# A change to a kernel

A Trainium2 kernel in raw Bass. Each change is traced through the code before it is run; then its result is given, and at the end why.

## The inputs

From the reference program:

~~~python
D_MODEL = 1024
BATCH = 1
SEQ = 512
DEPTH = 1
CHUNK = 64
Q_BLOCK = 128
SB_HEADS = 8
SB_HEAD_DIM = 64
SB_WIDTH = SB_HEADS * SB_HEAD_DIM
RET_HEADS = 4
RET_KEY_DIM = 128
RET_VALUE_DIM = 128
RET_QK_WIDTH = RET_HEADS * RET_KEY_DIM
RET_V_WIDTH = RET_HEADS * RET_VALUE_DIM
D_FF = 4 * D_MODEL
RMS_EPS = 1e-6
GN_EPS = 1e-5
ROPE_BASE = 10000.0
SPLIT_SIZES = (SB_WIDTH, SB_WIDTH, SB_WIDTH,
               RET_QK_WIDTH, RET_QK_WIDTH, RET_V_WIDTH, RET_V_WIDTH,
               D_MODEL, D_MODEL)
SPLIT_POINTS = tuple(int(p) for p in np.cumsum(SPLIT_SIZES)[:-1])
W_IN_COLS = int(sum(SPLIT_SIZES))
kernel_name = "sandwich_macaron_stickbreak_retention_hybrid"
_drawn_inputs = setup_inputs
def setup_inputs(seed: int = 0) -> dict:
    key = jax.random.key(seed)
    ks = jax.random.split(key, 20)
    def dense(k, fan_in, fan_out):
        return jax.random.normal(k, (DEPTH, fan_in, fan_out), jnp.float32) * fan_in ** -0.5
    def gain(k):
        return 1.0 + 0.02 * jax.random.normal(k, (DEPTH, D_MODEL), jnp.float32)
    return {
        "x": jax.random.normal(ks[0], (BATCH, SEQ, D_MODEL), jnp.float32),
        "g_ffn1_pre": gain(ks[1]),
        "g_ffn1_post": gain(ks[2]),
        "w_ffn1_gate": dense(ks[3], D_MODEL, D_FF),
        "w_ffn1_up": dense(ks[4], D_MODEL, D_FF),
        "w_ffn1_down": dense(ks[5], D_FF, D_MODEL),
        "g_mix_pre": gain(ks[6]),
        "w_in": dense(ks[7], D_MODEL, W_IN_COLS),
        "w_proj_sb": dense(ks[8], SB_WIDTH, D_MODEL),
        "w_proj_ret": dense(ks[9], RET_V_WIDTH, D_MODEL),
        "w_out": dense(ks[10], D_MODEL, D_MODEL),
        "g_mix_post": gain(ks[11]),
        "g_ffn2_pre": gain(ks[12]),
        "g_ffn2_post": gain(ks[13]),
        "w_ffn2_gate": dense(ks[14], D_MODEL, D_FF),
        "w_ffn2_up": dense(ks[15], D_MODEL, D_FF),
        "w_ffn2_down": dense(ks[16], D_FF, D_MODEL),
    }
def setup_inputs(seed=0):
    import zlib
    import numpy as np
    out = dict(_drawn_inputs(seed))
    spreads = {}
    factors = {'g_ffn1_pre': 2.904,
     'g_ffn1_post': 4.391,
     'g_mix_post': 11.022,
     'g_ffn2_pre': 19.849,
     'g_ffn2_post': 33.831}
    for name, (base, spread) in spreads.items():
        noise = np.random.default_rng([zlib.crc32(name.encode()), seed]).standard_normal(out[name].shape)
        drawn = base * np.exp(spread * noise) if base else spread * noise
        out[name] = __import__('jax').numpy.asarray(drawn.astype(out[name].dtype))
    for name, factor in factors.items():
        out[name] = (out[name] * factor).astype(out[name].dtype)
    return out
~~~

## The kernel

This version passes the check below. Parts that the changes do not touch are left out, as marked.

~~~python
from contextlib import ExitStack
import numpy as np
import concourse.bass as bass
from concourse import mybir
ALU = mybir.AluOpType
ACT = mybir.ActivationFunctionType
F32 = mybir.dt.float32
F32R = mybir.dt.float32r
P = 128
T = 512
D = 1024
KD = D // P
TT = T // P
FF = 4096
NF = FF // P
SBH, SBD = 8, 64
RH, RD = 4, 128
PAIRS = SBH * SBD // P
RMS_EPS, GN_EPS = 1e-6, 1e-5
ARENA = 212832
UNIT = KD * P
SLOTS = 4
AHEAD = 2
HALF = T // 2
KH = KD // 2
PRODUCTS = 7
NG = NF // 2
PE_ORDER = (1, 2, 6, 7, 5, 4, 3)
SPLIT_ORDER = (1, 2, 7, 6, 5, 4, 3)
DOWN_ORDER = (1, 7, 6, 4, 5, 2, 3)
DOWN_UNITS = 8
CHUNKS = 4
LEFT = 3
PLACE = {7: 0, 5: 1, 4: 2, 3: 3, 1: 4, 2: 5, 6: 6}
RAW11, RAW21, RAW12, RAW22 = range(4)
FIRST_SPLITS = ((RAW11, 0, UNIT), (RAW21, 0, UNIT // 2), (RAW21, UNIT // 2, UNIT // 2), (RAW12, 0, UNIT // 2),
                (RAW12, UNIT // 2, UNIT // 2), (RAW22, 0, UNIT // 2), (RAW22, UNIT // 2, UNIT // 2))
FIRST_FREE = {1: 5, 2: 5, 6: 6}
def made(p, m):
    return p * PRODUCTS + PE_ORDER.index(m) + 1
def splits(p, m):
    return p * PRODUCTS + SPLIT_ORDER.index(m) + 1
U_UP1 = 0
U_DOWN1 = U_UP1 + PRODUCTS * NG
U_V = U_DOWN1 + PRODUCTS * DOWN_UNITS
U_HEADS = U_V + 8
U_MERGE = U_HEADS + 5 * PAIRS
U_OUT = U_MERGE + 4 * KD
U_UP2 = U_OUT + KD
U_DOWN2 = U_UP2 + PRODUCTS * NG
U_END = U_DOWN2 + PRODUCTS * DOWN_UNITS
def raw_turn(u):
    return (u // SLOTS - (PRODUCTS - SLOTS) * NG // SLOTS * ((u >= U_DOWN1) + (u >= U_DOWN2))
            - 9 * ((u >= U_V) + (u >= U_END)))
C_QSB, C_KSB, C_VSB, C_QR, C_KR, C_VR, C_GR, C_GATE_SB, C_GATE_RET = 0, 4, 8, 12, 16, 20, 24, 28, 36
IDENT, EPS, MEAN, NEG_TRI, NEG_ONES = 0, 128, 130, 258, 386
# ... lines 57 to 62 stand in the diff
    c[:, IDENT:IDENT + P] = np.eye(P)
    c[:, MEAN:MEAN + P] = 1.0 / RD
    c[:, NEG_TRI:NEG_TRI + P] = np.where(p[:, None] >= p[None, :], -1.0, 0.0)
    c[:, NEG_ONES:NEG_ONES + P] = -1.0
    c[:, EPS] = RMS_EPS
    c[:, EPS + 1] = GN_EPS
    log_gamma = np.log(1.0 - 2.0 ** (-5.0 - np.arange(RH)))
    lag = np.arange(T)[None, :] - p[:, None]
    decay = np.where(lag[:, None] >= 0, np.exp(np.maximum(lag, 0)[:, None] * log_gamma[None, :, None]), 0.0)
    decay = (decay * RD ** -0.5).astype(np.float32)
    half = RD // 2
    inv = (np.float32(10000.0) ** (-np.arange(half, dtype=np.float32) / np.float32(half))).astype(np.float32)
    ang = (np.arange(T, dtype=np.float32)[None, :] * inv[:, None]).astype(np.float32)
    cos, sin = np.cos(ang.astype(np.float64)), np.sin(ang.astype(np.float64))
    rope = np.stack([np.concatenate([cos, cos]), np.concatenate([sin, -sin])], 1).astype(np.float32)
    return c, decay, rope
FILLS = [("q", 0), ("k", 0)]
for _p in range(PAIRS):
    FILLS += [("qr", _p), ("kr", _p)] + ([("q", _p + 1), ("k", _p + 1)] if _p + 1 < PAIRS else []) + [("g", _p)]
FILL_COL = {"q": C_QSB, "k": C_KSB, "qr": C_QR, "kr": C_KR, "g": C_GR}
SHARE = (15, 13, 11, 9, 6)
def schedule_heads():
    steps = []
    for p in range(PAIRS):
        steps += [[(p, 0, b), (p, 1, b)] for b in reversed(range(TT))]
        steps += [[(p, 2, b), (p, 2, b - 1)] for b in range(TT - 1, 0, -2)]
    fill = [("mm", f, k) for f in range(len(FILLS)) for k in range(KD)]
    fill += [("gate", j, k) for j in range(2) for k in range(KD)]
    per_pair = 12
    gn_at = {3: "a", 5: "d", 7: "e", 8: "g", 9: "f"}
    groups = []
    for n in range(per_pair * PAIRS + 12):
        step, half = n // 2, n % 2
        group = []
        if half == 0:
            if 1 <= step <= len(steps) and steps[step - 1][0][1] < 2:
                group += [("s", tile) for tile in steps[step - 1]]
            if step < len(steps):
                group += [("z", tile) for tile in steps[step]]
            if 2 <= step < len(steps) + 2:
                group += [("o", tile) for tile in steps[step - 2]]
        elif step < len(steps) and steps[step][0][1] < 2:
            group += [("split", tile) for tile in steps[step]]
        p, r = n // per_pair, n % per_pair
        if r == 11 and p < PAIRS:
            group.append(("sb_out", p))
        if p >= 1 and r in gn_at:
            group.append(("gn_" + gn_at[r], p - 1))
        groups.append(group)
    share = [SHARE[b] for b in reversed(range(TT))] + [SHARE[TT]] * (len(steps) // PAIRS - TT)
    dealt = [0]
    for n in range(len(groups)):
        dealt.append(dealt[-1] + share[n // 2 % len(share)])
    lead, last = 2 * KD + 4, per_pair * PAIRS - 6
    need = (len(FILLS) - 1) * KD
    events, at = fill[:lead], lead
    for n, group in enumerate(groups):
        events += group
        if n < last:
            upto = lead + (need - lead) * dealt[n + 1] // dealt[last]
        elif n < last + 2:
            upto = need + KD // 2 * (n + 1 - last)
        else:
            upto = need + KD + (len(fill) - need - KD) * (n - 1 - last) // (len(groups) - last - 2)
        events += fill[at:upto]
        at = upto
    return events
def chain_first(events):
    ordered, held = [], []
    split_ahead = False
    for ev in events:
        if ev[0] == "z" and ev[1][1] < 2:
            split_ahead = True
        if split_ahead and ev[0] in ("mm", "gate"):
            held.append(ev)
            continue
        ordered.append(ev)
        if ev[0] == "split" and ev[1][1] == 1:
            ordered += held
            held, split_ahead = [], False
    return ordered
def build(nc, x, gains, w_gate1, w_up1, w_down1, w_in, w_proj_sb, w_proj_ret, w_out,
          w_gate2, w_up2, w_down2, const, decay_t, rope_t, x_mid, out):
    with ExitStack() as ctx:
        base = -(-nc.sbuf_base // 32) * 32
        ctx.enter_context(nc.sbuf_tensor("arena", [P, ARENA // 4], F32))
        top = [0]
        def place(name, shape, dt=F32, at=None):
            size = -(-int(np.prod(shape[1:])) * 4 // 32) * 32
            off = top[0] if at is None else at
            if at is None:
                top[0] += size
            assert off + size <= ARENA, (name, off + size)
            return nc.alloc_sbuf_tensor_at(name, shape, dt, offset=base + off), off + size
        small_at = ARENA - 5 * 32 - 8 * P - CONST_BYTES
        cst, e = place("cst", [P, CONST_COLS], at=small_at)
        ssq, e = place("ssq", [P, 2 * TT], at=e)
        std, e = place("std", [P, 2 * TT], at=e)
        rstd, e = place("rstd", [P, 2 * TT], at=e)
        v_sum, e = place("v_sum", [P, TT, RH], at=e)
        tri, e = place("tri", [P, 2 * P], F32R, at=e)
        x_tok, _ = place("x_tok", [P, TT, D])
        h_at = top[0]
# ... lines 166 to 180 stand in the diff
        s4_hi, e = place("s4_hi", [P, KH, HALF], F32R, at=e)
        s4, _ = place("s4", [P, KH, HALF], at=e)
        s4_lo, e = place("s4_lo", [P, KH, HALF], F32R, at=e)
        assert e == h_at
        a1_hi, e = place("a1_hi", [P, KD, HALF], F32R, at=h_at)
        a1_lo, e = place("a1_lo", [P, KD, HALF], F32R, at=e)
        s1_hi, e = place("s1_hi", [P, KH, HALF], F32R, at=e)
        s1, _ = place("s1", [P, KH, HALF], at=e)
        s1_lo, e = place("s1_lo", [P, KH, HALF], F32R, at=e)
        s2_hi, e = place("s2_hi", [P, KH, HALF], F32R, at=e)
        s2, _ = place("s2", [P, KH, HALF], at=e)
        s2_lo, e = place("s2_lo", [P, KH, HALF], F32R, at=e)
        s3_hi, e = place("s3_hi", [P, KH, HALF], F32R, at=ea)
        s3, _ = place("s3", [P, KH, HALF], at=e)
        s3_lo, e = place("s3_lo", [P, KH, HALF], F32R, at=e)
        a1, e1 = place("a1", [P, KD, HALF], at=e)
        m7_c, _ = place("m7_c", [P, T], at=e)
        m1_c, e = place("m1_c", [P, T], at=e1)
        u2_c, e = place("u2_c", [P, T], at=e)
        assert e <= small_at
        d_sum, e = place("d_sum", [P, DOWN_UNITS, UNIT], at=h_at)
        d_m1_raw = [place(f"d_m1_raw{i}", [P, UNIT], at=at)[0] for i, at in
# ... lines 203 to 214 stand in the diff
        xn_m, e = place("xn_m", [P, 2, D], at=e)
        assert e <= small_at
        g_m, e = place("g_m", [P, 2, D], at=act_at + 2 * NG * HALF * 4)
        junk_m, e = place("junk_m", [P, D], at=e)
        quarter = NG * HALF * 4
        g_f, e = place("g_f", [P, 2, D], at=act_at + 4096)
        b22_hi, e = place("b22_hi", [P, UNIT], F32R, at=e)
        a21_hi, e = place("a21_hi", [P, KH, HALF], F32R, at=act_at + quarter + 4096)
        b22_lo, e = place("b22_lo", [P, UNIT], F32R, at=act_at + quarter + 12288)
        a21_lo, e = place("a21_lo", [P, KH, HALF], F32R, at=act_at + 2 * quarter + 4096)
        xn_f, e = place("xn_f", [P, 2, D], at=act_at + 3 * quarter + 4096)
        junk_f, e = place("junk_f", [P, D], at=e)
# ... lines 227 to 234 stand in the diff
        gn_c, e2 = place("gn_c", [P, T], at=e2)
        cum_hi, e2 = place("cum_hi", [P, 2, 2, T - P], F32R, at=e2)
        assert e2 <= TT * D * 4
        sp, e3 = place("sp", [P, 2, T], at=region)
        wt, e3 = place("wt", [P, 4, T], at=e3)
        gn_t, e3 = place("gn_t", [P, T], at=e3)
        cum_lo, e3 = place("cum_lo", [P, 2, 2, T - P], F32R, at=e3)
        cum, e3 = place("cum", [P, 2, T - P], at=e3)
        assert e3 <= en
        v_sb, e3 = place("v_sb", [P, TT, T], at=en)
        v_r, e3 = place("v_r", [P, TT, T], at=e3)
        qk_hi, e3 = place("qk_hi", [P, 2, 2, T], F32R, at=e3)
        qk_lo, e3 = place("qk_lo", [P, 2, 2, T], F32R, at=e3)
# ... lines 248 to 254 stand in the diff
        o_r_hi, e4 = place("o_r_hi", [P, RH, T], F32R, at=e4)
        gn_l, _ = place("gn_l", [P, RH, T], at=e4)
        o_r_lo, e4 = place("o_r_lo", [P, RH, T], F32R, at=e4)
        sig, e6 = place("sig", [P, 4, T], at=region)
        tm, e6 = place("tm", [P, 2, 2, T], at=e6)
        assert e6 <= en
        m_hi, e5 = place("m_hi", [P, KD, T], F32R, at=en)
        m_lo, e5 = place("m_lo", [P, KD, T], F32R, at=e5)
        assert e5 <= oe, (e5, oe)
        ps = ctx.enter_context(nc.psum_tensor("ps", [P, 8, T], F32))
        def sem(name):
            return ctx.enter_context(nc.semaphore(name))
        raw_full = [sem(f"raw_full{i}") for i in range(SLOTS)]
        w_hi_done, w_lo_done, unit_done = sem("w_hi_done"), sem("w_lo_done"), sem("unit_done")
        ident_in, const_in, tables_in = sem("ident_in"), sem("const_in"), sem("tables_in")
        x_in = [sem(f"x_in{t}") for t in range(TT)]
        g_in = [sem(f"g_in{i}") for i in range(6)]
        y_ready, y_squared, y_std, y_rstd, y_scaled, x_done = (
            sem("y_ready"), sem("y_squared"), sem("y_std"), sem("y_rstd"), sem("y_scaled"), sem("x_done"))
        x_squared, x_std, x_rstd, xn_done, xt_done, h_hi_done, h_lo_done = (
            sem("x_squared"), sem("x_std"), sem("x_rstd"), sem("xn_done"), sem("xt_done"), sem("h_hi_done"),
            sem("h_lo_done"))
        silu_done, a_done = sem("silu_done"), sem("a_done")
        f_sum, l_hi_done, l_lo_done = sem("f_sum"), sem("l_hi_done"), sem("l_lo_done")
        r_load = [sem(f"r_load{q}") for q in range(DOWN_UNITS)]
        r_full = [sem(f"r_full{q}") for q in range(DOWN_UNITS)]
        y_squared_first, y_first = sem("y_squared_first"), sem("y_first")
        m1_in = [sem(f"m1_in{i}") for i in range(SLOTS)]
        t1_made = sem("t1_made")
        r_neg, d_copied, d_summed, y_half, m1_added = (
            sem("r_neg"), sem("d_copied"), sem("d_summed"), sem("y_half"), sem("m1_added"))
        xn_first, xt_first, hi_first, lo_first, w_head_hi, w_head_lo = (
            sem("xn_first"), sem("xt_first"), sem("hi_first"), sem("lo_first"), sem("w_head_hi"), sem("w_head_lo"))
        a1_kept, comb_done, s_hi_done, s_lo_done = sem("a1_kept"), sem("comb_done"), sem("s_hi_done"), sem("s_lo_done")
        t_done, copied, summed = sem("t_done"), sem("copied"), sem("summed")
        x_left = [sem("x_left0"), sem("x_left1")]
        v_ready, v_copied = sem("v_ready"), sem("v_copied")
        q_hi_done, q_lo_done, rope_mul, rope_done, g_copied = (
            sem("q_hi_done"), sem("q_lo_done"), sem("rope_mul"), sem("rope_done"), sem("g_copied"))
        z_ready, l_step, sp_raw, sp_ready, cum_done, s_done = (
            sem("z_ready"), sem("l_step"), sem("sp_raw"), sem("sp_ready"), sem("cum_done"), sem("s_done"))
        w_raw_done, w_masked, w_ret, o_done = sem("w_raw_done"), sem("w_masked"), sem("w_ret"), sem("o_done")
        osb_hi_done, osb_lo_done = sem("osb_hi_done"), sem("osb_lo_done")
        v_summed, v_centred = sem("v_summed"), sem("v_centred")
        x_spilled, x_early, x_back, tri_done = sem("x_spilled"), sem("x_early"), sem("x_back"), sem("tri_done")
        sp_hi_done, sp_lo_done, cum_hi_done, cum_lo_done = (
            sem("sp_hi_done"), sem("sp_lo_done"), sem("cum_hi_done"), sem("cum_lo_done"))
        gn_copied, gn_squared, gn_var, gn_std = (
            sem("gn_copied"), sem("gn_squared"), sem("gn_var"), sem("gn_std"))
        gate_abs, gate_exp, gate_ln, gate_log, gate_scaled, gate_made = (
            sem("gate_abs"), sem("gate_exp"), sem("gate_ln"), sem("gate_log"), sem("gate_scaled"), sem("gate_made"))
        gn_v, or_hi_done, or_lo_done = sem("gn_v"), sem("or_hi_done"), sem("or_lo_done")
        sig_done, tm_done, m_done, m_hi_done, m_lo_done = (
            sem("sig_done"), sem("tm_done"), sem("m_done"), sem("m_hi_done"), sem("m_lo_done"))
        out_stored = sem("out_stored")
        def wait(eng, s, value):
            if isinstance(value, int) and value <= 0:
                return
            eng.wait_ge(s, value)
        def cum_count(i):
            return 6 * (i // 8) + min(i % 8 + 1, 6) if i >= 0 else 0
        def c(col, n=P):
            return cst[:, col:col + n]
        events = schedule_heads()
        score_tiles = [e[1] for e in events if e[0] == "z"]
        sb_tiles = [t for t in score_tiles if t[1] < 2]
        ret_tiles = [t for t in score_tiles if t[1] == 2]
        o_tiles = [e[1] for e in events if e[0] == "o"]
        s_tiles = [e[1] for e in events if e[0] == "s"]
        assert o_tiles == score_tiles and s_tiles == sb_tiles
        O_SB, O_RET, FILL = 4, 5, 6
        GATE_BANK = (6, 7)
        G_PRE1, G_POST1, G_PRE_MIX, G_POST_MIX, G_PRE2, G_POST2 = range(6)
        G_TILE = (g_f[:, 0, :], g_m[:, 0, :], g_m[:, 1, :], g_f[:, 0, :], g_f[:, 1, :], g_m[:, 0, :])
        XN, JUNK = (xn_f, xn_m, xn_f), (junk_f, junk_m, junk_f)
        B_UP, B_M2, B_DOWN = (0, 1), 2, 3
        B_GATE, B_FIRST_UP = ((4, 1), (0, 1)), (2, 3)
        LAST = SLOTS
        def merge_bank(par, j):
            return ((6, 7, 0, 1), (2, 3, 4, 5))[par][j]
        def v_slot(j):
            return j + 1 if j in (4, 5) else j % SLOTS
        def half_units(stage_unit):
            return UNIT // 2 if stage_unit % 4 >= 2 else UNIT
        def unit_cols(u):
            return half_units(u - U_MERGE) if U_MERGE <= u < U_OUT else UNIT
# ... lines 341 to 354 left out
        def left_of(m, c):
            j, half = {1: (0, 1), 7: (0, 0), 6: (0, 0), 4: (1, 0), 5: (0, 1), 2: (1, 1), 3: (0, 0)}[m]
            return act[:, j, half, c * CHUNKS:(c + 1) * CHUNKS, :]
# ... lines 358 to 370 left out
        FIRST_AT = {RAW11: (w_hi[PLACE[1]], w_lo[PLACE[1]]), RAW21: (w_hi[PLACE[2]], w_lo[PLACE[2]]),
                    RAW12: (w_hi[PLACE[6]], w_lo[PLACE[6]]), RAW22: (b22_hi, b22_lo)}
        block = ctx.enter_context(nc.Block())
        @block.sync
        def _(sp_eng):
            def load(u, slot, src, cols=UNIT):
# ... lines 377 to 385 left out
            def ffn_loads(fi, u0, wg, wu, wd, x_src):
# ... lines 387 to 449 left out
                sp_eng.wait_ge(l_lo_done, (fi * PRODUCTS + DOWN_ORDER.index(4) + 1) * CHUNKS)
# ... lines 451 to 486 left out
            with sp_eng.Fori(0, KD) as d:
                load(d * 4 + U_MERGE, 0, cols(w_in, d + C_GATE_SB))
                load(d * 4 + U_MERGE + 1, 1, cols(w_in, d + C_GATE_RET))
                load(d * 4 + U_MERGE + 2, 2, cols(w_proj_sb, d), UNIT // 2)
                load(d * 4 + U_MERGE + 3, 3, cols(w_proj_ret, d), UNIT // 2)
            sp_eng.wait_ge(x_spilled, 16 * TT)
            sp_eng.wait_ge(s_done, len(sb_tiles))
            sp_eng.wait_ge(gn_v, 2 * PAIRS)
# ... lines 495 to 512 left out
        def _(pe):
# ... lines 514 to 527 left out
            def product(bank, w_at, src_hi, src_lo, first, last, out_cols=slice(0, T)):
                (slot, col) = w_at
                wh, wl = w_hi[slot][:, col:col + P], w_lo[slot][:, col:col + P]
# ... lines 531 to 533 left out
            def row_product(bank, s_hi, s_lo, slot, col, first, last):
                wh, wl = w_hi[slot][:, col:col + T], w_lo[slot][:, col:col + T]
# ... lines 536 to 558 left out
            def first_gate_head():
                pe.wait_ge(lo_first, 2)
                wh, wl = FIRST_AT[RAW11]
                for part in range(2):
# ... lines 563 to 566 left out
                    for f in range(2):
                        o = ps[:, B_GATE[0][0], f * HALF:(f + 1) * HALF]
# ... lines 569 to 576 left out
            def blocks(bank, weights, hi, lo, first, last):
                for f in range(2):
                    o = ps[:, bank, f * HALF:(f + 1) * HALF]
# ... lines 580 to 590 left out
            def product_of(m, bank):
                stream = {1: A11, 2: A12, 3: (s4_hi, s4_lo), 4: A22, 5: (s1_hi, s1_lo), 6: (s2_hi, s2_lo),
                          7: (s3_hi, s3_lo)}[m]
                blocks(bank, (w_hi[PLACE[m]], w_lo[PLACE[m]]), *stream, m in (1, 2, 7), m in (2, 3, 4)
# ... lines 595 to 663 left out
            def down_unit(fi, ud, u, tiles=(0, 1), last=False):
                ph, q = divmod(u, DOWN_UNITS)
                m, n = DOWN_ORDER[ph], u // 2
                wh, wl, lh, ll = w_hi[u % SLOTS], w_lo[u % SLOTS], l_hi[n % LEFT], l_lo[n % LEFT]
# ... lines 668 to 677 left out
            def down(fi, u0, between):
                ud = u0 + PRODUCTS * NG
                for n in range(PRODUCTS * CHUNKS):
                    m = DOWN_ORDER[n // CHUNKS]
                    if n % CHUNKS == 0:
# ... lines 683 to 693 left out
                    pe.wait_ge(l_lo_done, PRODUCTS * CHUNKS * fi + n + 1)
                    if n < PRODUCTS * CHUNKS - 1:
# ... lines 696 to 861 left out
            pe.wait_ge(osb_lo_done, PAIRS)
            def merge(d, par, waits, first=0):
                for j, (hi, lo, nk) in enumerate(((h_hi, h_lo, KD), (h_hi, h_lo, KD),
                                                  (o_sb_hi, o_sb_lo, PAIRS), (o_r_hi, o_r_lo, RH))):
# ... lines 866 to 925 left out
        def _(act_eng):
            act_eng.dma_start(cst[:, 0:MEAN], const[:, 0:MEAN]).then_inc(ident_in, 16)
            act_eng.preload_act_table_set("sqrt_and_others")
            def split(u, slot, turn, cols=UNIT):
                act_eng.wait_ge(raw_full[slot], turn * 16 + 16)
                wait(act_eng, unit_done, u - (SLOTS - 1))
                act_eng.activation(w_hi[slot][:, 0:cols], w_raw[:, slot, 0:cols], ACT.Copy).then_inc(w_hi_done, 1)
# ... lines 933 to 988 left out
            def head_hi():
                act_eng.wait_ge(raw_full[RAW11], 16)
                act_eng.activation(FIRST_AT[RAW11][0][:, 0:UNIT // 2], w_raw[:, RAW11, 0:UNIT // 2], ACT.Copy
# ... lines 992 to 1000 left out
            def weights_hi(fi, u0, p, m):
                slot = PLACE[m]
                if m in (1, 2, 3):
# ... lines 1004 to 1006 left out
                    act_eng.activation(w_hi[slot][:, :], w_raw[:, raw, :], ACT.Copy).then_inc(w_hi_done, 1)
                else:
                    sum_made(fi, p, m)
                    act_eng.activation(w_hi[slot][:, :], w_sum[slot][:, :], ACT.Copy).then_inc(w_hi_done, 1)
# ... lines 1011 to 1017 left out
            def first_hi(fi, u0, i):
                raw, c0, cols = FIRST_SPLITS[i]
                if fi == 0 and i == 0:
                    c0, cols = UNIT // 2, UNIT // 2
# ... lines 1022 to 1051 left out
            def ffn(fi, u0, between):
# ... lines 1053 to 1102 left out
                for n in range(1, PRODUCTS * CHUNKS):
# ... lines 1104 to 1107 left out
                    if n == 2 * CHUNKS:
                        act_eng.preload_act_table_set("sqrt_and_others")
                    if 5 <= n < 5 + CHUNKS:
# ... lines 1111 to 1119 left out
            def chunk_hi(fi, ud, n):
                ph, c = divmod(n, CHUNKS)
                m = DOWN_ORDER[ph]
                act_eng.wait_ge(unit_done, ud + 2 * (n - LEFT) + 2 if n >= LEFT else ud - PRODUCTS + n + 1)
                if m == 1:
                    act_eng.wait_ge(a_done, NF * fi + 2 * CHUNKS * (c + 1))
                elif m in (7, 6, 5, 3):
                    act_eng.wait_ge(f_sum, 16 * fi + CHUNKS * (7, 6, 5, 3).index(m) + c + 1)
                act_eng.activation(l_hi[n % LEFT][:, :, :], left_of(m, c), ACT.Copy).then_inc(l_hi_done, 1)
            def unit_hi(fi, ud, u):
# ... lines 1130 to 1146 left out
                act_eng.activation(w_hi[u % SLOTS][:, :], src, ACT.Copy).then_inc(w_hi_done, 1)
# ... lines 1148 to 1191 left out
            def split_v(j):
                act_eng.wait_ge(raw_full[j % SLOTS], raw_turn(U_V + j) * 16 + 16)
                act_eng.wait_ge(unit_done, U_V - (4, 2)[j - 4])
                act_eng.activation(w_hi[v_slot(j)][:, :], w_raw[:, j % SLOTS, :], ACT.Copy).then_inc(w_hi_done, 1)
# ... lines 1196 to 1355 left out
        def _(dve):
            def split(u, slot, cols=UNIT):
                dve.wait_ge(w_hi_done, u + 1)
                dve.tensor_tensor(w_lo[slot][:, 0:cols], w_raw[:, slot, 0:cols],
                                  w_hi[slot][:, 0:cols].bitcast(F32), ALU.subtract).then_inc(w_lo_done, 1)
# ... lines 1361 to 1409 left out
            def head_lo():
                cs = slice(0, UNIT // 2)
# ... lines 1412 to 1446 left out
            def weights_lo(fi, u0, p, m):
# ... lines 1448 to 1451 left out
                else:
                    if m in (6, 7):
                        dve.wait_ge(t_done, p * 4 + (fi * N_T - {6: 1, 7: 2}[m]))
                    whole_w = w_sum[slot][:, :]
                dve.tensor_tensor(w_lo[slot][:, :], whole_w, w_hi[slot][:, :].bitcast(F32), ALU.subtract
                                  ).then_inc(w_lo_done, 1)
            def first_lo(u0, i):
                raw, c0, cols = FIRST_SPLITS[i]
                if u0 == U_UP1 and i == 0:
                    c0, cols = UNIT // 2, UNIT // 2
# ... lines 1462 to 1470 left out
            def sum_t3(fi, u0, p):
# ... lines 1472 to 1474 left out
                dve.tensor_tensor(w_sum[PLACE[7]][:, :], w_raw[:, RAW22, :], w_raw[:, RAW12, :], ALU.subtract
                                  ).then_inc(t_done, 1)
            def sum_t1(fi, u0, p):
                free(u0, p, 5)
                dve.tensor_tensor(w_sum[PLACE[5]][:, :], w_raw[:, RAW12, :], w_raw[:, RAW11, :], ALU.subtract
                                  ).then_inc(t_done, 1)
            def sum_t2(fi, u0, p):
# ... lines 1482 to 1484 left out
                dve.tensor_tensor(w_sum[PLACE[6]][:, :], w_sum[PLACE[7]][:, :],
                                  w_raw[:, RAW11, :], ALU.add).then_inc(t_done, 1)
            def sum_t4(fi, u0, p):
# ... lines 1488 to 1490 left out
                dve.tensor_tensor(w_sum[PLACE[4]][:, :], w_raw[:, RAW21, :],
                                  w_sum[PLACE[6]][:, :], ALU.subtract).then_inc(t_done, 1)
# ... lines 1493 to 1518 left out
            def ffn(fi, u0, between):
# ... lines 1520 to 1579 left out
                for n in range(PRODUCTS * CHUNKS):
# ... lines 1581 to 1608 left out
            def chunk_lo(fi, n):
                ph, c = divmod(n, CHUNKS)
                dve.wait_ge(l_hi_done, PRODUCTS * CHUNKS * fi + n + 1)
                dve.tensor_tensor(l_lo[n % LEFT][:, :, :], left_of(DOWN_ORDER[ph], c),
                                  l_hi[n % LEFT][:, :, :].bitcast(F32), ALU.subtract).then_inc(l_lo_done, 1)
            def unit_lo(ud, u):
# ... lines 1615 to 1623 left out
                dve.tensor_tensor(w_lo[u % SLOTS][:, :], src, w_hi[u % SLOTS][:, :].bitcast(F32), ALU.subtract
# ... lines 1625 to 1631 left out
            def down_sum(fi, n):
                step, c = divmod(n, CHUNKS)
                a21, a11, a22, a12 = left_of(7, c), left_of(1, c), left_of(4, c), left_of(2, c)
                split_before = PRODUCTS * CHUNKS * fi
                wait(dve, f_sum, 16 * fi + n + 1 - CHUNKS if step else 0)
                if step == 0:
                    dve.wait_ge(a_done, NF * fi + 2 * CHUNKS * (c + 1))
                    dve.tensor_tensor(a21, a21, a11, ALU.subtract).then_inc(f_sum, 1)
                elif step == 1:
                    dve.wait_ge(l_lo_done, split_before + CHUNKS + c + 1)
# ... lines 1642 to 1645 left out
                else:
                    dve.wait_ge(l_lo_done, split_before + 2 * CHUNKS + c + 1)
# ... lines 1648 to 1693 left out
            def split_v(j):
                dve.wait_ge(w_hi_done, U_V + j + 1)
                dve.tensor_tensor(w_lo[v_slot(j)][:, :], w_raw[:, j % SLOTS, :], w_hi[v_slot(j)][:, :].bitcast(F32),
# ... lines 1697 to 1938 left out
~~~

## The check

Each version is built for the chip and then run in the instruction-level simulator with its race detector on. The run must end, and the outputs must be finite and agree with the reference within bounds. A version can fail by a data race, a semaphore race, a deadlock, NaN or inf, wrong values, a read of memory that it has not written, or a refusal by the build. The simulator fills memory that was never written with NaN and refuses most reads of bytes that still belong to an earlier tile.

## Change 1, to the kernel above

~~~diff
--- before.py
+++ after.py
@@ -57,6 +57,7 @@
 CONST_COLS = 514
 CONST_BYTES = 2080
 LINE = 2048
+STEP = 32
 def constants():
     p = np.arange(P)
     c = np.zeros((P, CONST_COLS), np.float32)
@@ -166,15 +167,18 @@
         h_hi, _ = place("h_hi", [P, KD, T], F32R)
         h_lo, _ = place("h_lo", [P, KD, T], F32R)
         w_raw, _ = place("w_raw", [P, SLOTS, UNIT])
-        w_hi, w_lo, w_sum = [], [], []
+        w_hi, w_lo, w_sum, w_at = [], [], [], []
         for i in range(PRODUCTS):
             if i == SLOTS:
-                mix_at = top[0]
+                mix_at = top[0] + STEP
+            top[0] += STEP
+            w_at.append(top[0])
             w_hi.append(place(f"w_hi{i}", [P, UNIT], F32R)[0])
+            top[0] += STEP
+            w_at.append(top[0])
             w_sum.append(place(f"w_sum{i}", [P, UNIT], at=top[0])[0])
             w_lo.append(place(f"w_lo{i}", [P, UNIT], F32R)[0])
         act_at = top[0]
-        assert act_at % LINE == 0
         act, ea = place("act", [P, 2, 2, NG, HALF], at=act_at)
         a22_hi, e = place("a22_hi", [P, KH, HALF], F32R, at=0)
         a22_lo, e = place("a22_lo", [P, KH, HALF], F32R, at=e)
@@ -203,12 +207,10 @@
                     enumerate((ea + 3 * UNIT * 4, ea, ea + UNIT * 4, 0))]
         d_t1 = [place(f"d_t1_{q}", [P, UNIT], at=at)[0] for q, at in
                 ((4, ea + 3 * UNIT * 4), (5, 2 * UNIT * 4), (6, 3 * UNIT * 4), (7, ea + 4 * UNIT * 4))]
-        l_hi, l_lo, e = [], [], mix_at
+        l_hi, l_lo = [], []
         for i in range(LEFT):
-            l_hi.append(place(f"l_hi{i}", [P, CHUNKS, HALF], F32R, at=e)[0])
-            l_lo.append(place(f"l_lo{i}", [P, CHUNKS, HALF], F32R, at=e + UNIT * 4)[0])
-            e += 2 * UNIT * 4
-        assert e <= act_at
+            l_hi.append(place(f"l_hi{i}", [P, CHUNKS, HALF], F32R, at=w_at[2 * (SLOTS + i)])[0])
+            l_lo.append(place(f"l_lo{i}", [P, CHUNKS, HALF], F32R, at=w_at[2 * (SLOTS + i) + 1])[0])
         d_m1, e = place("d_m1", [P, 2, T], at=ea)
         d_m7, e = place("d_m7", [P, 2, T], at=e)
         d_u2, e = place("d_u2", [P, 2, T], at=e)
@@ -227,8 +229,7 @@
         assert e <= ea
         decay, e = place("decay", [P, RH, T], at=mix_at)
         rope, e = place("rope", [P, 2, T], at=e)
-        region = e
-        assert region % LINE == 0
+        region = e + (2 * (PRODUCTS - SLOTS) - 1) * STEP
         en = region + 6 * D * 4
         sp_hi, e2 = place("sp_hi", [P, 2, T], F32R, at=0)
         sp_lo, e2 = place("sp_lo", [P, 2, T], F32R, at=e2)
@@ -248,7 +249,7 @@
         qk_r, e3 = place("qk_r", [P, 2, T], at=e3)
         g_r, e3 = place("g_r", [P, T], at=e3)
         proj_t, e3 = place("proj_t", [P, T], at=e3)
-        oe = (small_at - 4 * PAIRS * T * 4) // LINE * LINE
+        oe = small_at - 4 * PAIRS * T * 4
         assert e3 <= oe, (e3, oe)
         o_sb_hi, e4 = place("o_sb_hi", [P, PAIRS, T], F32R, at=oe)
         o_sb_lo, e4 = place("o_sb_lo", [P, PAIRS, T], F32R, at=e4)
~~~

### Trace

1. The diff in order.
 - Constants: `STEP = 32` is added; `LINE` stays.
 - Weight loop: 32 bytes are skipped before each `w_hi[i]` and before each `w_sum[i]`/`w_lo[i]`. The addresses go into `w_at`, `mix_at` becomes `top[0] + STEP`, and the `act_at % LINE` assertion goes.
 - `l_hi`/`l_lo`: placed at `w_at[2 * (SLOTS + i)]` and the next entry instead of a running `e`. The assertion against `act_at` goes.
 - `region = e + (2 * (PRODUCTS - SLOTS) - 1) * STEP`; its assertion goes.
 - `oe`: the rounding down to 2048 goes.
 No instruction, semaphore or PSUM bank changes.

2. Weight addresses. `x_tok` takes 0..16384, `h_hi` and `h_lo` reach 49152, `w_raw` reaches 65536. Each weight buffer is 1024 * 4 = 4096 bytes. First trip: top 65568, `w_hi[0]` 65568..69664, then top 69696, `w_lo[0]` 69696..73792. Each trip adds 8256. At i = 4 top is 98560, so `mix_at` = 98592, which equals `w_at[8]`.
 - w_hi4 98592..102688, w_lo4 102720..106816
 - w_hi5 106848..110944, w_lo5 110976..115072
 - w_hi6 115104..119200, w_lo6 119232..123328
 `act_at` = 123328 (was 122880, +448) and `ea` = 188864 (was 188416). `w_sum[i]` passes `at=top[0]` after the step, so it still coincides with `w_lo[i]`.

3. Do the left chunks still sit on whole weight buffers? `l_hi[i]` is 4 * 256 * 4 = 4096 bytes at `w_at[8]`, `w_at[10]`, `w_at[12]`, that is w_hi4, w_hi5, w_hi6. `l_lo[i]` is at `w_at[9]`, `w_at[11]`, `w_at[13]`, that is w_lo4..6. This is the old pairing exactly, and the down phase takes its weights from `u % SLOTS`, slots 0 to 3. The dropped `e` is reassigned by `d_m1, e = place("d_m1", ..., at=ea)`. Closed.

4. Space above `ea`, limit `small_at` = 212832 - 160 - 1024 - 2080 = 209568. `s3_hi`, `s3_lo`: 188864 + 8192 = 197056. `a1` reaches 205248, `m1_c` 207296, `u2_c` 209344, with 224 bytes left. `d_t1_7` at ea + 16384 ends at 209344. `d_m1`, `d_m7`, `d_u2` reach 201152 and `xn_m` adds 8192: 209344. Every assertion holds. `assert e == h_at` concerns 0..16384, before the first step, and is untouched.

5. Head area. `decay` 98592..106784, `rope` 106784..110880. `region` = 110880 + 5 * 32 = 111040, old 110592 + 448. `en` = 111040 + 24576 = 135616 = `act_at` + 12288, as before (135168 - 122880). Everything placed from `region` or `en` therefore keeps its offset to everything placed from `act_at`: `tm` still ends at 127424 where `g_f` starts, and `b22_hi` still starts at `en`. Scratch sum: sp 4096 + wt 8192 + gn_t 2048 + cum_lo 6144 + cum 3072 = 23552, inside 24576.

6. Output area. `v_sb`, `v_r`, `qk_hi`, `qk_lo` take 32768, `qk_r`, `g_r`, `proj_t` take 8192: e3 = 176576. `oe` = 209568 - 32768 = 176800, so `e3 <= oe` holds with 224 bytes. Four buffers of 8192 end at 209568 exactly, where `cst` starts; no overlap, since the end is exclusive. `m_lo` ends at 168384. Would the old rounding have fitted? It gives 176128 < 176576 and the assertion would stop, so its removal is required by the shift and consistent with it.

7. Which overlaps are new? The blocks no longer shift together: w_hi4 by 288, w_lo5 by 384, w_hi6 by 416, region by 448, `oe` by 672. Four new ones need an order.
 - `rope` 106784..106816 on the tail of w_lo4 (`l_lo[0]`).
 - `sp` 111040..115136 on the first 32 bytes of w_hi6.
 - `sig` row 1, 113088..115136, on the same 32 bytes.
 - `o_r_hi` 193184..201376 on the head of `xn_m` (201152), `o_sb_hi` tail on `junk_f` (184768), and `o_sb_lo` tail on `s3_lo` (192960).

8. Rope on `l_lo[0]`: could the table DMA land while the last left chunk is being read? The last chunk is n = 27, and 27 % 3 = 0, so `l_lo[0]` is read by the last down units. Rope already covered w_hi5, which `v_slot(4)` = 5 gives to V unit 4. A correct load of rope must follow PE's V unit 4, and that follows every down unit on PE. The Trainium skill's tensor engine page says MATMULs start and complete in program order, so the same wait covers chunk 27. The load's wait itself is left out; the argument rests on the overlap with slot 5 in the passing layout.

9. `sp` on w_hi6: V unit 5 uses slot 6. Suspicion: does ACT or DVE write `sp` while PE still reads w_hi6? `sp` derives from a z tile, whose matmuls use heads units numbered from `U_HEADS` = `U_V` + 8. All V matmuls precede them on PE in that unit numbering, so completion of z implies V unit 5 is finished. `split_v(5)` wrote w_hi6 before that. Closed in either row of `sp`.

10. `sig` row 1 against the second FFN: `PLACE[6]` is 6, so w_hi6 is written by the first splits of that phase. Before, it covered sig rows 2 and 3 (114688..118784); now it also covers 32 bytes of row 1. If rows alternate by merge parity, rows 2 and 3 serve d = 7, later than rows 0 and 1, so a wait for the later rows is enough. w_lo5 now reaches only rows 0 and 1, as before. The row assignment and wait lines are left out, so this closes only on that likely reading. Similarly w_lo4 on rope: rope's last reader is the fourth pair's rotation, whole phases earlier.

11. Output overlaps. `xn_m` is read by the pre-mix transposes that produce `h_hi`; `o_r_hi` is produced from head results that need `h_hi`. `junk_f` and `xn_f` are next written by post-mix and second-FFN norms, after the output product that depends on all merge reads of `o_sb_*`. `s3_lo` needs the transposed second-FFN input, later still. These already overlapped neighbouring parts of the same pairs of phases. No early DMA into `ea` is printed before the merge; the `d_m1_raw` loads belong to the down phase.

12. Legality: every new offset is a multiple of 32 (98592, 111040, 123328, 176800), above the 4-byte element alignment. Access shapes are unchanged, so no operand changes its legality. The parameter `w_at` of `product` merely shadows the list. Gap bytes are inside no tensor, so nothing reads them.

13. Weighing: no space, bounds or name fault is found, and the act-relative layout is preserved exactly. The riskiest new access is the 32-byte touch of `sig`/`sp` on w_hi6. For `sp`, the order comes from PE running V unit 5 before any z tile. For `sig`, it depends on waits not printed that already guard later rows. A data race there is the only remaining alternative. The forecast is a pass.

Verdict before the run: it passes the check (chance of passing: 88 in 100).

### Result

The version passed the check. It also gave the right result on a Trainium2 chip.

## Why change 1 passed

A near version failed with a data race:

~~~text
RaceCondition: Single-core race (core 0)
WRITE(g_f_122) without proper synchronization with prior op READ(m_hi_154) which is PE instruction #5003, but this WRITE is only synchronized with PE instructions through #4992. The current op is SDMA packets on HWDGE queue of SP (qSPDynamicHW) engines 0,1,2,3,4,5,6,7,8,9,10,11,12,13,14,15 (#182 on engine 0).
Prior Instruction I-3785 :  PE Matmult out=[dt.float32@ps_set+512:[[4096, 128], [1, 512]]] in=[dt.float32r@w_lo0_61_set+512:[[1024, 128], [1, 512]], dt.float32r@m_hi_154_set:[[4096, 128], [1, 128]]] start_tensor_calc=False stop_tensor_calc=False tile_size=(128, 128) tile_position=(0, 0) 
[cut]
~~~

From that version to this one:

~~~diff
--- before.py
+++ after.py
@@ -171,5 +171,5 @@
         for i in range(PRODUCTS):
             if i == SLOTS:
-                mix_at = top[0]
+                mix_at = top[0] + STEP
             top[0] += STEP
             w_at.append(top[0])
@@ -230,5 +230,5 @@
         decay, e = place("decay", [P, RH, T], at=mix_at)
         rope, e = place("rope", [P, 2, T], at=e)
-        region = e
+        region = e + (2 * (PRODUCTS - SLOTS) - 1) * STEP
         en = region + 6 * D * 4
         sp_hi, e2 = place("sp_hi", [P, 2, T], F32R, at=0)
~~~

The boundary that decides is the one between the gain tile and the merge buffer. `g_f` is placed at `act_at + 4096`: 127424..135616. `m_hi` is placed at `en`. With `mix_at = top[0] + STEP` and `region = e + (2 * (PRODUCTS - SLOTS) - 1) * STEP`, `region` is 111040 and `en` is 135616, so `m_hi` begins on the byte where `g_f` ends. In the kernel before the change both were 135168.

The near version had the gaps among the weights, so `act_at` was already 123328, but `mix_at` was 98560 and `region = e` gave 110848. Then `en` was 135424, and the first 192 bytes of `m_hi` lay on the end of `g_f`. The two lines add 32 and 160 bytes, exactly those 192.

The message names that pair: an SP-queue DMA writing `g_f` against matmul #5003 reading `m_hi`, ordered only through PE #4992. Its read covers the first 512 bytes per partition. The writer is likely the load of `G_PRE2` into `g_f[:, 1, :]`, the row holding those bytes; the load lines are left out.

The rule comes from the message and the code: where tensors share bytes, a DMA write needs an order after the last PE read. That load had no such order and needed none while the tensors were disjoint.

The trace in hindsight. The forecast was right. Step 5 decided it: `en` stays 12288 above `act_at`, with `b22_hi`, hence the end of `g_f`, at `en`. It never named `m_hi` against `g_f` as the risk.

Step 7 is false: "Four new ones need an order". It lists six pairs itself and omits others, such as the tail of `o_sb_lo` (to 193184) on `d_m7` (from 192960).

Step 12 is false: "Gap bytes are inside no tensor". Gap 102688..102720 lies in `decay` and 106816..106848 in `rope`.

Step 10 guessed the row assignment of `sig`. Steps 8 and 11 rested on left-out loads and waits. Step 13 is false where it says "the act-relative layout is preserved exactly": that holds for `region` and `en`, but `oe` moved by 672 bytes and `mix_at` by 288, against 448 for `act_at`. The pass settles the new overlaps, of 32 bytes in steps 8 to 10 and of 224 bytes in step 11, for the race detector; the chip run gave the right result but proves no order.

To carry over. When padding shifts one group of hand-placed buffers, recompute every boundary between tensors placed from different bases, here `g_f` from `act_at` and `m_hi` from `en`. A DMA load with no order after the neighbour's readers is safe only while the two stay disjoint.
